# A change to a kernel

A Trainium2 kernel in raw Bass. Each change is traced through the code before it is run; then its result is given, and at the end why.

## The inputs

From the reference program:

~~~python
D_MODEL = 1024
BATCH = 1
SEQ = 256
DEPTH = 2
ATTN_HEADS = 8
HEAD_DIM = 64
ATTN_WIDTH = ATTN_HEADS * HEAD_DIM
LRU_BLOCKS = 8
LRU_BLOCK_W = 64
LRU_WIDTH = LRU_BLOCKS * LRU_BLOCK_W
MIX_WIDTH = ATTN_WIDTH + LRU_WIDTH
IN_COLS = 3 * ATTN_WIDTH + 2 * LRU_WIDTH
DILATED_PAIRS = ((128, 1), (512, 4), (2048, 16))
Q_BLOCK = 128
ROT_DIM = HEAD_DIM // 4
ROPE_THETA = 500000.0
ATTN_SCALE = 1.0 / math.sqrt(HEAD_DIM)
NEG_INF = -1e30
CONV_W = 4
LRU_C = 8.0
D_FF = 3584
N_EXPERTS = 8
TOP_K = 2
N_DENSE = (DEPTH + 1) // 2
N_MOE = DEPTH // 2
RMS_EPS = 1e-6
kernel_name = "hymba_dilated_rglru_moe_trunk"
_drawn_inputs = setup_inputs
def setup_inputs(seed: int = 0) -> dict:
    key = jax.random.key(seed)
    ks = jax.random.split(key, 26)
    f32 = jnp.float32
    def nrm(k, shape, fan_in):
        return jax.random.normal(k, shape, f32) * (fan_in ** -0.5)
    def gain(k, shape):
        return 1.0 + 0.02 * jax.random.normal(k, shape, f32)
    x = jax.random.normal(ks[0], (BATCH, SEQ, D_MODEL), f32)
    offset = jax.random.randint(ks[1], (BATCH, 1), 0, 4096, dtype=jnp.int32)
    positions = (offset + jnp.arange(SEQ, dtype=jnp.int32)[None, :]).astype(jnp.int32)
    u = jax.random.uniform(ks[2], (DEPTH, LRU_WIDTH), f32, 0.9, 0.999)
    a0 = u ** (1.0 / LRU_C)
    lru_lambda = jnp.log(a0) - jnp.log1p(-a0)
    return {
        "x": x,
        "positions": positions,
        "pre_mix_g": gain(ks[3], (DEPTH, D_MODEL)),
        "w_in": nrm(ks[4], (DEPTH, D_MODEL, IN_COLS), D_MODEL),
        "conv_w": nrm(ks[5], (DEPTH, CONV_W, LRU_WIDTH), CONV_W),
        "conv_b": 0.02 * jax.random.normal(ks[6], (DEPTH, LRU_WIDTH), f32),
        "w_rgate": nrm(ks[7], (DEPTH, LRU_BLOCKS, LRU_BLOCK_W, LRU_BLOCK_W), LRU_BLOCK_W),
        "b_rgate": 0.02 * jax.random.normal(ks[8], (DEPTH, LRU_WIDTH), f32),
        "w_igate": nrm(ks[9], (DEPTH, LRU_BLOCKS, LRU_BLOCK_W, LRU_BLOCK_W), LRU_BLOCK_W),
        "b_igate": 0.02 * jax.random.normal(ks[10], (DEPTH, LRU_WIDTH), f32),
        "lru_lambda": lru_lambda,
        "attn_out_g": gain(ks[11], (DEPTH, ATTN_WIDTH)),
        "lru_out_g": gain(ks[12], (DEPTH, LRU_WIDTH)),
        "w_out": nrm(ks[13], (DEPTH, MIX_WIDTH, D_MODEL), MIX_WIDTH),
        "post_mix_g": gain(ks[14], (DEPTH, D_MODEL)),
        "pre_ffn_g": gain(ks[15], (DEPTH, D_MODEL)),
        "post_ffn_g": gain(ks[16], (DEPTH, D_MODEL)),
        "dense_w_gate": nrm(ks[17], (N_DENSE, D_MODEL, D_FF), D_MODEL),
        "dense_w_up": nrm(ks[18], (N_DENSE, D_MODEL, D_FF), D_MODEL),
        "dense_w_down": nrm(ks[19], (N_DENSE, D_FF, D_MODEL), D_FF),
        "router_w": nrm(ks[20], (N_MOE, D_MODEL, N_EXPERTS), D_MODEL),
        "moe_w_gate": nrm(ks[21], (N_MOE, N_EXPERTS, D_MODEL, D_FF), D_MODEL),
        "moe_w_up": nrm(ks[22], (N_MOE, N_EXPERTS, D_MODEL, D_FF), D_MODEL),
        "moe_w_down": nrm(ks[23], (N_MOE, N_EXPERTS, D_FF, D_MODEL), D_FF),
    }
def setup_inputs(seed=0):
    import zlib
    import numpy as np
    out = dict(_drawn_inputs(seed))
    spreads = {}
    factors = {'b_rgate': 8.0, 'b_igate': 8.0}
    for name, (base, spread) in spreads.items():
        noise = np.random.default_rng([zlib.crc32(name.encode()), seed]).standard_normal(out[name].shape)
        drawn = base * np.exp(spread * noise) if base else spread * noise
        out[name] = __import__('jax').numpy.asarray(drawn.astype(out[name].dtype))
    for name, factor in factors.items():
        out[name] = (out[name] * factor).astype(out[name].dtype)
    return out
~~~

## The kernel

This version passes the check below. Parts that the changes do not touch are left out, as marked.

~~~python
from contextlib import ExitStack
import math
import numpy as np
import concourse.bass as bass
from concourse import mybir
F32 = mybir.dt.float32
F32R = mybir.dt.float32r
I32 = mybir.dt.int32
ALU = mybir.AluOpType
ACT = mybir.ActivationFunctionType
AX_X = mybir.AxisListType.X
P = 128
T = 256
TT = T // P
D = 1024
DK = D // P
LAYERS = 2
HEADS, DH = 8, 64
AW = HEADS * DH
LW = 512
LJ = LW // P
ROT = DH // 4
HALF = ROT // 2
TAPS = 4
FF = 3584
EXPERTS = 8
EPS = 1e-6
NEG = -1e30
SCALE = 1.0 / math.sqrt(DH)
UCOLS = 2048
HCOLS = UCOLS // 2
RING = 7
AHEAD = 7
FC = UCOLS // DK
NCH = FF // FC
FPC = FC // P
EC = 512
ENC = FF // EC
ETC = EC // P
C = 128
NCHUNK = -(-T // C)
NCAND = (NCHUNK - 1) * EXPERTS
NEXTRA = (2 * T - 1) // C
NITEM = EXPERTS + NEXTRA
IN_ORDER = [6, 7, 8, 9, 0, 1, 2, 3, 4, 5]
OUT_ORDER = [2, 3, 0, 1]
def dense_units():
    order = [("gate", 0), ("up", 0)]
    for c in range(1, NCH):
        order += [("gate", c), ("up", c), ("down", c - 1)]
    return order + [("down", NCH - 1)]
def expert_units():
    def two(kind, c):
        return [(kind, c, 0), (kind, c, 1)]
    order = two("gate", 0) + two("up", 0)
    for c in range(1, ENC):
        order += two("gate", c) + two("up", c) + two("down", c - 1)
    return order + two("down", ENC - 1)
DENSE_UNITS = dense_units()
EXPERT_UNITS = expert_units()
NEU = len(EXPERT_UNITS)
PRE = []
# ... lines 63 to 67 left out
NPRE = len(PRE)
assert NEU % RING == 0 and (2 * NEU) % AHEAD == 0
PRE_AT = {u: n for n, u in enumerate(PRE)}
PARAM_COLS = [("conv_w", LAYERS * LJ * TAPS),
# ... lines 72 to 74 left out
CONST_COLS = [("ident", P), ("tri", P), ("iota", P), ("mask", T), ("inv_freq", HALF),
              ("first", EXPERTS), ("chunk0", NCAND), ("cand_e", NCAND), ("nth", NEXTRA)]
def columns(table):
    at, out = 0, {}
    for name, n in table:
        out[name] = (at, at + n)
        at += n
    return out, at
PAR, NPAR = columns(PARAM_COLS)
CON, NCON = columns(CONST_COLS)
# ... lines 85 to 87 left out
    def put(name, v):
        a, b = CON[name]
        c[:, a:b] = v
# ... lines 91 to 103 left out
PRE_MIX, ATTN, POST_MIX, PRE_FFN, POST_FFN = range(5)
def stat(layer, which, tt):
    return (layer * 5 + which) * TT + tt
def build(nc, x, positions, consts, params, gains, gate_blocks, in_units, out_units,
          dense_gate, dense_up, dense_down, moe_gate, moe_up, moe_down, out):
    with ExitStack() as ctx:
        def sb(name, shape, dt=F32):
            return ctx.enter_context(nc.sbuf_tensor(name, shape, dt))
        def sem(name):
            return ctx.enter_context(nc.semaphore(name))
# ... lines 114 to 116 left out
        xs = sb("xs", [P, TT, D])
        hn = sb("hn", [P, TT, D])
        hT_hi = sb("hT_hi", [P, DK, T], F32R)
        hT_lo = sb("hT_lo", [P, DK, T], F32R)
        gain = sb("gain", [P, 3, D])
# ... lines 122 to 145 left out
        rstd = sb("rstd", [P, 10 * LAYERS])
# ... lines 147 to 161 left out
        def flat(t):
            return t[:, :, :].rearrange("p a b -> p (a b)")
        v_at = hn[:, :, 0:AW]
# ... lines 165 to 177 left out
        y_sum = qk
        q_hi, k_hi = act_hi, act_lo
        q_lo, k_lo = hT_lo[:, 0:LJ, :], hT_hi[:, 0:LJ, :]
        psum = ctx.enter_context(nc.psum_tensor("psum", [P, 8, 512], F32))
        ps = [psum[:, i, :] for i in range(8)]
        NORM_BANKS = (0, 1, 6, 7)
        def cc(name, a=None, b=None):
            lo, hi = CON[name]
            return con[:, lo + (a or 0):(lo + b) if b is not None else hi]
        def pc(name, i):
            lo, _ = PAR[name]
            return par[:, lo + i:lo + i + 1]
        ident = cc("ident")
# ... lines 191 to 200 left out
        half_done = sem("half_done")
# ... lines 202 to 205 left out
        hn_ready = sem("hn_ready")
# ... lines 207 to 230 left out
        v_evac = sem("v_evac")
# ... lines 232 to 248 left out
        silu_ready = sem("silu_ready")
# ... lines 250 to 266 left out
        tok_hi_ready = sem("tok_hi_ready")
        tok_ready = sem("tok_ready")
        ye_ready = sem("ye_ready")
        comb_ready = sem("comb_ready")
# ... lines 271 to 275 left out
        def _(sync):
            sync.dma_start(xs[:, 0, :], x[0]).then_inc(x_loaded[0], 16)
            sync.dma_start(xs[:, 1, :], x[1]).then_inc(x_loaded[1], 16)
            sync.dma_start(gain[:, 0, :], gains[0:1].partition_broadcast(P)).then_inc(pre_gain_loaded, 16)
            sync.dma_start(con[:, :], consts).then_inc(consts_loaded, 16)
            sync.dma_start(par[:, :], params).then_inc(params_loaded, 16)
# ... lines 282 to 293 left out
            def item_loads(item, expert, units=EXPERT_UNITS):
                for n, (kind, c, i) in enumerate(units):
                    sync.wait_ge(lo_ready, item * (2 * NEU) + 2 * (NPRE + n - RING + 1))
                    sync.dma_start(ring[:, (NPRE + n) % RING, :],
                                   source_e[kind][expert, 2 * c + i]).then_inc(unit_loaded[(NPRE + n) % RING], 16)
# ... lines 299 to 307 left out
            for tt in range(TT):
                sync.wait_ge(x_updated, TT * (2 * LAYERS - 1) + tt + 1)
                sync.dma_start(out[tt], xs[:, tt, :]).then_inc(stored, 16)
            sync.wait_ge(stored, 16 * TT)
        @block.gpsimd
# ... lines 313 to 328 left out
        def _(pe):
            def product(dst, stationary, moving, start, stop):
                s_hi, s_lo = stationary
                m_hi, m_lo = moving
                pe.matmul(dst, s_hi, m_hi, start=start, stop=False)
                pe.matmul(dst, s_hi, m_lo, start=False, stop=False)
                return pe.matmul(dst, s_lo, m_hi, start=False, stop=stop)
            def half_at(h):
                return w_hi[:, h % AHEAD, :], w_lo[:, h % AHEAD, :]
            def cols(w, lo, n, width):
                return lambda k: tuple(v[:, k * width + lo:k * width + lo + n] for v in w)
            def hT(k, a=0, b=T):
                return hT_hi[:, k, a:b], hT_lo[:, k, a:b]
            def norm_transposes(layer, which):
                n = 2 * layer + (which == PRE_FFN)
                if n == 0:
                    pe.wait_ge(consts_loaded, 16)
                for tt in range(TT):
                    pe.wait_ge(hn_ready, TT * n + tt + 1)
                    for b, bank in enumerate(NORM_BANKS):
                        for k in (2 * b, 2 * b + 1):
                            mm = pe.transpose(ps[bank][:, (k % 2) * T + tt * P:(k % 2) * T + tt * P + P],
                                              hn[:, tt, k * P:(k + 1) * P], ident)
                        if tt == TT - 1:
                            mm.then_inc(norm_tr, 1)
            def norm_wait(layer, which, s):
                pe.wait_ge(hT_ready, 4 * (2 * layer + (which == PRE_FFN)) + 2 * (s + 1))
            def channels(n, bank, layer=None):
                for s in range(2):
                    if layer is not None:
                        norm_wait(layer, PRE_MIX, s)
                    pe.wait_ge(lo_ready, 2 * n + s + 1)
                    for j in range(2):
                        w = cols(half_at(2 * n + s), j * P, P, FC)
                        for k in range(4):
                            mm = product(ps[bank + j][:, 0:T], w(k), hT(4 * s + k),
                                         start=(s == 0 and k == 0), stop=(s == 1 and k == 3))
                    mm.then_inc(half_done, 1)
            def tokens(n, bank, at, halves=(0, 1)):
                for s in halves:
                    pe.wait_ge(lo_ready, 2 * n + s + 1)
                    w = cols(half_at(2 * n + s), 0, FC, FC)
                    for tt in range(TT):
                        for k in range(4):
                            mm = product(ps[bank + tt][:, at * FC:(at + 1) * FC],
                                         hT(4 * s + k, tt * P, (tt + 1) * P), w(k),
                                         start=(s == 0 and k == 0), stop=(s == 1 and k == 3))
                    mm.then_inc(half_done, 1)
            def last_rows(n, stationary):
                pe.wait_ge(lo_ready, 2 * n + 2)
                for tt in range(TT):
                    for s in range(2):
                        for half in range(2):
                            w = cols(half_at(2 * n + s), half * 512, 512, D)(0)
                            mm = product(ps[2 + 2 * tt + half], stationary(s, tt), w, start=False, stop=(s == 1))
                        if tt == TT - 1:
                            mm.then_inc(half_done, 1)
                    if tt == 0:
                        mm.then_inc(tile0_done, 1)
# ... lines 388 to 426 left out
                def scores(h):
                    if h >= 2:
                        pe.wait_ge(masked_ready, HEADS * layer + h - 1)
                    lo = (h % 2) * DH
                    def q(a, b):
                        return q_hi[lo:lo + DH, h // 2, a:b], q_lo[lo:lo + DH, h // 2, a:b]
                    def k(a, b):
                        return k_hi[lo:lo + DH, h // 2, a:b], k_lo[lo:lo + DH, h // 2, a:b]
                    product(ps[h % 2][:, 0:P], q(0, P), k(0, P), start=True, stop=True)
                    product(ps[h % 2][:, P:3 * P], q(P, T), k(0, T), start=True, stop=True).then_inc(scores_ready, 1)
                def turn(h):
                    pe.wait_ge(probs_ready, HEADS * layer + h + 1)
                    if h >= 2:
                        pe.wait_ge(probsT_ready, HEADS * layer + h - 1)
                    for b in range(3):
                        mm = pe.transpose(ps[4 + h % 2][:, b * P:(b + 1) * P], probs[:, h % 2, b * P:(b + 1) * P], ident)
                    mm.then_inc(probs_tr, 1)
                def weigh(h):
                    pe.wait_ge(probsT_ready, HEADS * layer + h + 1)
                    if h == 0:
                        pe.wait_ge(v_evac, layer + 1)
                    d = slice(h * DH, (h + 1) * DH)
                    pT = probsT[:, h % 2, :]
                    pe.matmul(ps[6][:, d], pT[:, 0:P], v_at[:, 0, d], start=True, stop=True)
                    pe.matmul(ps[7][:, d], pT[:, P:2 * P], v_at[:, 0, d], start=True, stop=False)
                    pe.matmul(ps[7][:, d], pT[:, 2 * P:3 * P], v_at[:, 1, d],
                              start=False, stop=True).then_inc(pv_done, 1)
# ... lines 454 to 460 left out
                def project(n, s, k):
                    pe.wait_ge(lo_ready, 2 * n + s + 1)
                    for tt in range(TT):
                        for half in range(2):
                            w = cols(half_at(2 * n + s), half * 512, 512, D)(0)
                            mm = product(ps[2 + 2 * tt + half], hT(k, tt * P, (tt + 1) * P), w,
                                         start=(k == LJ), stop=False)
                    mm.then_inc(half_done, 1)
# ... lines 469 to 484 left out
            def dense():
                norm_transposes(0, PRE_FFN)
                for n, (kind, c) in enumerate(DENSE_UNITS):
# ... lines 488 to 498 left out
                    for s in range(2):
# ... lines 500 to 510 left out
                        else:
                            at = T * (kind == "up")
                            for f in range(FPC):
                                w = cols(half_at(2 * n + s), f * P, P, FC)
                                for k in range(4):
                                    mm = product(ps[bank + f][:, at:at + T], w(k), hT(4 * s + k),
                                                 start=(s == 0 and k == 0), stop=(s == 1 and k == 3))
                        mm.then_inc(half_done, 1)
            mixer(0)
            dense()
# ... lines 521 to 537 left out
            pe.matmul(ps[4][:, 2 * EXPERTS:3 * EXPERTS], ones[:, :], mask_te[:, 0, :], start=True, stop=False)
            pe.matmul(ps[4][:, 2 * EXPERTS:3 * EXPERTS], ones[:, :], mask_te[:, 1, :],
                      start=False, stop=True).then_inc(slots_mm, 1)
            def gather(b):
                for k in range(4):
                    for tt in range(TT):
                        mm = pe.matmul(ps[b][:, k * C:(k + 1) * C],
                                       hn[:, tt, (4 * b + k) * P:(4 * b + k + 1) * P], pick[:, tt, :],
                                       start=(tt == 0), stop=(tt == TT - 1))
                mm.then_inc(gathered, 1)
            pe.wait_ge(pick_ready, 1)
            gather(0)
            gather(1)
            pe.wait_ge(routed, 1)
            extras = pe.value_load(extra_i[0:1, 0:1], min_val=0, max_val=NEXTRA)
            with pe.Fori(0, extras + EXPERTS) as item:
                def turn_prod(c):
                    pe.wait_ge(prod_ready, item * ENC + (NCH + c + 1))
                    for f in range(ETC):
                        mm = pe.transpose(ps[6][:, f * C:(f + 1) * C], prod[:, c % 2, f * P:(f + 1) * P], ident)
                    mm.then_inc(prod_tr, 1)
                for n, (kind, c, i) in enumerate(EXPERT_UNITS):
                    if (kind, c) == ("gate", 0):
                        pe.wait_ge(tok_ready, item * 2 + (i + 1))
                    if (kind, c, i) == ("gate", 1, 0):
                        pe.wait_ge(comb_added, item * 4 + 1)
                    if (kind, c, i) == ("up", c, 0) and c >= 1:
                        turn_prod(c - 1)
                    if (kind, c, i) == ("down", ENC - 2, 1):
                        pe.wait_ge(silu_ready, item * ENC + (NCH + ENC))
                        pe.wait_ge(pick_ready, item + 2)
                        gather(0)
                        turn_prod(ENC - 1)
                    if kind == "down" and i == 0:
                        pe.wait_ge(act_ready, item * ENC + (NCH + c + 1))
                    for s in range(2):
                        h = 2 * (NPRE + n) + s
                        pe.wait_ge(lo_ready, item * (2 * NEU) + (h + 1))
                        if kind == "down":
                            f = 2 * i + s
# ... lines 578 to 582 left out
                        else:
                            w = cols(half_at(h), 0, EC, EC)
                            for k in range(2):
                                kk = 4 * i + 2 * s + k
                                mm = product(ps[2 * (c % 2) + (kind == "up")], hT(kk, 0, C), w(k),
                                             start=(kk == 0), stop=(kk == DK - 1))
                        mm.then_inc(half_done, 1)
                    if (kind, c, i) == ("down", 0, 1):
                        pe.wait_ge(pick_g_ready, item + 1)
                        for tt in range(TT):
                            mm = pe.transpose(ps[7][:, tt * P:(tt + 1) * P], pick_g[:, tt, :], ident)
                        mm.then_inc(pick_tr, 1)
                gather(1)
                pe.wait_ge(pick_gT_ready, item + 1)
                pe.wait_ge(ye_ready, item + 1)
                for o, bank in enumerate((2, 3, 6, 7)):
                    tt, half = o // 2, o % 2
                    pe.matmul(ps[bank], pick_gT[:, tt * P:(tt + 1) * P],
                              ye[:, half * 512:(half + 1) * 512], start=True, stop=True).then_inc(comb_ready, 1)
        @block.scalar
        def _(act):
            act.dma_start(pos_i[:, :], positions).then_inc(pos_loaded, 16)
            def load_layer(layer):
                if layer == 0:
                    act.wait_ge(cleared, 2)
                else:
                    act.wait_ge(gates_mm, LJ * layer)
                act.dma_start(gain[:, 1:3, :], gains[LAYERS * 2 + 2 * layer:LAYERS * 2 + 2 * layer + 2]
                              .partition_broadcast(P)).then_inc(gain_loaded, 16)
                for h in range(2):
                    act.dma_start(blocks[h * 64:(h + 1) * 64, :, :, h * 64:(h + 1) * 64],
                                  gate_blocks[layer, h]).then_inc(blocks_loaded[h], 16)
            def load_pre_gain(n):
                act.wait_ge(hn_ready, TT * n)
                act.dma_start(gain[:, 0, :], gains[n:n + 1].partition_broadcast(P)).then_inc(pre_gain_loaded, 16)
            split_next = [0]
            def split_hi(h, item=None):
                n = h // 2
                loaded, done = 16 * (n // RING + 1), h - AHEAD + 1
                if item is not None:
                    loaded, done = item * (16 * NEU // RING) + loaded, item * (2 * NEU) + done
                if h % 2 == 0:
                    act.wait_ge(unit_loaded[n % RING], loaded)
                if h >= AHEAD:
                    act.wait_ge(half_done, done)
                act.activation(w_hi[:, h % AHEAD, :], ring[:, n % RING, (h % 2) * HCOLS:(h % 2 + 1) * HCOLS],
                               ACT.Copy).then_inc(hi_ready, 1)
            def keep_up(units, halves=AHEAD):
                while split_next[0] < 2 * units + halves:
                    split_hi(split_next[0])
                    split_next[0] += 1
            def sumsq(r, rows):
                if r >= 1:
                    act.wait_ge(sumsq_ready, r)
                act.activation(junk[:, 0:rows.free_size()], rows, ACT.Square,
                               accum_out=ssq[:, r:r + 1]).then_inc(sumsq_ready, 1)
            def sumsq_x(layer, which):
                for tt in range(TT):
                    s = 2 * layer + (which == PRE_FFN)
                    if s == 0:
                        act.wait_ge(x_loaded[tt], 16)
                    else:
                        act.wait_ge(x_updated, TT * (s - 1) + tt + 1)
                    sumsq(stat(layer, which, tt), xs[:, tt, :])
            def tokens_of(tt):
                return psum[:, 2 + 2 * tt:4 + 2 * tt, :].rearrange("p a b -> p (a b)")
            def norm_hi(layer, which):
                n = 2 * layer + (which == PRE_FFN)
                for b, bank in enumerate(NORM_BANKS):
                    if n == 0 and b == 2:
                        keep_up(0, 1)
                    act.wait_ge(norm_tr, 4 * n + b + 1)
                    act.activation(hT_hi[:, 2 * b:2 * b + 2, :], ps[bank].rearrange("p (a t) -> p a t", a=2),
                                   ACT.Copy).then_inc(hT_hi_ready, 1)
            def small_functions():
                act.wait_ge(params_loaded, 16)
                a, b = PAR["router_w"]
                act.activation(rw_hi[:, :, :], par[:, a:b].rearrange("p (k e) -> p k e", k=DK),
                               ACT.Copy).then_inc(rw_hi_ready, 1)
                act.wait_ge(angles_ready, 1)
                act.activation(cs[:, :, :, :], small[:, 2:4, :, :], ACT.Sin).then_inc(cs_ready, 1)
                act.wait_ge(explam_ready, 1)
                act.activation(sp[:, 1, :], sp[:, 0, :], ACT.Exp, scale=-1.0).then_inc(explam_ready, 1)
            sumsq_x(0, PRE_MIX)
            def mixer(layer):
# ... lines 668 to 674 left out
                for i in range(2):
                    act.wait_ge(half_done, 2 * (first + i + 1))
                    act.activation(u_pad[:, 2 * i:2 * i + 2, TAPS - 1:], psum[:, 2 * i:2 * i + 2, 0:T],
                                   ACT.Copy).then_inc(u_evac, 1)
                    keep_up(first + i + 1)
                for i in range(2):
                    act.wait_ge(half_done, 2 * (first + i + 3))
                    act.activation(lru_g[:, 2 * i:2 * i + 2, :], psum[:, 4 + 2 * i:6 + 2 * i, 0:T],
                                   ACT.Gelu_apprx_tanh).then_inc(gelu_ready, 1)
# ... lines 684 to 709 left out
                               scale=1.0 / LW).then_inc(rmsR_ready, 1)
                for i, (bank, hi) in enumerate(((4, q_hi), (6, k_hi))):
                    act.wait_ge(qk_tr, 4 * layer + 2 * (i + 1))
                    act.activation(hi[:, :, :],
                                   psum[:, bank:bank + 2, :].rearrange("p b (a t) -> p (b a) t", a=2),
                                   ACT.Copy).then_inc(qkT_hi_ready, 1)
                act.wait_ge(half_done, 2 * (first + 10))
                act.activation(v_at, psum[:, 2:4, :], ACT.Copy).then_inc(v_evac, 1)
                for h in range(HEADS):
                    if h == 5:
                        act.wait_ge(mixR_f32, layer + 1)
                        act.activation(hT_hi[:, LJ:DK, :], lru_y[:, :, :], ACT.Copy).then_inc(mixR_hi, 1)
                    act.wait_ge(masked_ready, HEADS * layer + h + 1)
                    for tt, c in enumerate((slice(0, P), slice(P, 3 * P))):
                        ins = act.activation(probs[:, h % 2, c], masked[:, h % 2, c], ACT.Exp, scale=SCALE,
                                             bias=negmax[:, h % 2, 2 + tt:3 + tt], accum_out=den[:, h, tt:tt + 1])
                    ins.then_inc(probs_ready, 1)
                for tt in range(TT):
                    act.wait_ge(o_ready, TT * layer + tt + 1)
                    sumsq(stat(layer, ATTN, tt), o_at[:, tt, :])
                keep_up(first + 10)
                keep_up(first + 11)
                for b in range(2):
                    act.wait_ge(o_tr, 2 * layer + b + 1)
# ... lines 734 to 740 left out
                sumsq(stat(layer, POST_MIX, 0), tokens_of(0))
                act.wait_ge(half_done, 2 * (first + 14))
                sumsq(stat(layer, POST_MIX, 1), tokens_of(1))
                sumsq_x(layer, PRE_FFN)
# ... lines 745 to 750 left out
            for n, (kind, c) in enumerate(DENSE_UNITS):
                if kind == "up":
                    act.wait_ge(half_done, 2 * (n0 + n + 1))
                    bank = (0, 6)[c % 2]
                    act.activation(silu[:, c % 2, :].rearrange("p (f t) -> p f t", f=FPC), psum[:, bank:bank + 2, 0:T],
                                   ACT.Silu).then_inc(silu_ready, 1)
                if n + 1 < len(DENSE_UNITS):
                    keep_up(n0 + n + 1)
                if kind == "up":
                    act.wait_ge(prod_ready, c + 1)
                    act.activation(act_hi[:, FPC * (c % 2):FPC * (c % 2 + 1), :],
                                   prod[:, c % 2, :].rearrange("p (f t) -> p f t", f=FPC),
                                   ACT.Copy).then_inc(act_hi_ready, 1)
            act.wait_ge(tile0_done, 2)
            sumsq(stat(0, POST_FFN, 0), tokens_of(0))
            act.wait_ge(half_done, 2 * (n0 + len(DENSE_UNITS)))
            sumsq(stat(0, POST_FFN, 1), tokens_of(1))
            sumsq_x(1, PRE_MIX)
            mixer(1)
            act.wait_ge(top_diff, 1)
            act.activation(top[:, 3, :], top[:, 2, :], ACT.Exp).then_inc(exp_diff, 1)
            def tok_hi(first, banks=(0, 1)):
                for b in banks:
                    act.wait_ge(gathered, first + (b + 1))
                    act.activation(hT_hi[:, 4 * b:4 * b + 4, 0:C], ps[b].rearrange("p (k c) -> p k c", k=4),
                                   ACT.Copy).then_inc(tok_hi_ready, 1)
            tok_hi(0)
            act.wait_ge(routed, 1)
            extras = act.value_load(extra_i[0:1, 0:1], min_val=0, max_val=NEXTRA)
            with act.Fori(0, extras + EXPERTS) as item:
                def turned_hi(c):
                    act.wait_ge(prod_tr, item * ENC + (c + 1))
                    act.activation(act_hi[:, :, (c % 2) * P:(c % 2 + 1) * P], ps[6].rearrange("p (f c) -> p f c", f=ETC),
                                   ACT.Copy).then_inc(act_hi_ready, 1)
                for n, (kind, c, i) in enumerate(EXPERT_UNITS):
                    if kind == "up" and i == 1:
                        act.wait_ge(half_done, item * (2 * NEU) + 2 * (NPRE + n + 1))
                        act.activation(silu[:, c % 2, :], ps[2 * (c % 2)], ACT.Silu).then_inc(silu_ready, 1)
                    if kind == "gate" and i == 1 and c >= 1:
                        turned_hi(c - 1)
                    if (kind, c, i) == ("down", ENC - 2, 0):
                        turned_hi(ENC - 1)
                    if (kind, c, i) == ("down", ENC - 1, 0):
                        tok_hi(item * 2 + 2, (0,))
                    if (kind, c, i) == ("down", 0, 1):
                        act.wait_ge(pick_tr, item + 1)
                        act.activation(pick_gT, ps[7][:, 0:T], ACT.Copy).then_inc(pick_gT_ready, 1)
                    if (kind, c, i) == ("down", ENC - 1, 1):
                        act.wait_ge(half_done, item * (2 * NEU) + 2 * (NPRE + NEU))
                        act.activation(ye, psum[:, 4:6, :].rearrange("p a b -> p (a b)"),
                                       ACT.Copy).then_inc(ye_ready, 1)
                    for s in range(2):
                        split_hi(2 * (NPRE + n) + s + AHEAD, item)
                tok_hi(item * 2 + 2, (1,))
            for tt in range(TT):
                act.wait_ge(comb_added, (extras + EXPERTS) * 4 + (2 * tt - 1))
                sumsq(stat(1, POST_FFN, tt), y_sum[:, tt, :])
        @block.vector
        def _(dve):
            links = [0]
            def link(ins):
                links[0] += 1
                ins.then_inc(dve_chain, 1)
                dve.wait_ge(dve_chain, links[0])
            split_next = [0]
            def split_lo(h, item=None):
                ready = h + 1 if item is None else item * (2 * NEU) + (h + 1)
                dve.wait_ge(hi_ready, ready)
                dve.tensor_tensor(w_lo[:, h % AHEAD, :],
                                  ring[:, (h // 2) % RING, (h % 2) * HCOLS:(h % 2 + 1) * HCOLS],
                                  w_hi[:, h % AHEAD, :].bitcast(F32), ALU.subtract).then_inc(lo_ready, 1)
            def keep_up(units, halves=AHEAD):
                while split_next[0] < 2 * units + halves:
                    split_lo(split_next[0])
                    split_next[0] += 1
            def minus(dst, value, hi):
                return dve.tensor_tensor(dst, value, hi.bitcast(F32), ALU.subtract)
            dve.memset(ones[:, :], 1.0).then_inc(cleared, 1)
# ... lines 829 to 854 left out
            def router_lo():
                dve.wait_ge(rw_hi_ready, 1)
                a, b = PAR["router_w"]
                minus(rw_lo[:, :, :], par[:, a:b].rearrange("p (k e) -> p k e", k=DK), rw_hi[:, :, :])
            la, lb = PAR["lru_lambda"]
            lam = par[:, la:lb]
            def softplus_start():
                dve.wait_ge(params_loaded, 16)
                dve.scalar_tensor_tensor(out=sp[:, 0, :], in0=lam, scalar=-1.0, in1=lam, op0=ALU.mult,
                                         op1=ALU.max).then_inc(explam_ready, 1)
# ... lines 865 to 881 left out
            def normalise(layer, which):
                n = 2 * layer + (which == PRE_FFN)
                dve.wait_ge(pre_gain_loaded, 16 * (n + 1))
                for tt in range(TT):
                    r = stat(layer, which, tt)
                    dve.wait_ge(rstd_ready, r + 1)
                    dve.scalar_tensor_tensor(out=hn[:, tt, :], in0=xs[:, tt, :], scalar=rstd[:, r:r + 1],
                                             in1=gain[:, 0, :], op0=ALU.mult, op1=ALU.mult).then_inc(hn_ready, 1)
                for b, bank in enumerate(NORM_BANKS):
                    if n == 0 and b == 2:
                        keep_up(0, 1)
                    dve.wait_ge(hT_hi_ready, 4 * n + b + 1)
                    minus(hT_lo[:, 2 * b:2 * b + 2, :], ps[bank].rearrange("p (a t) -> p a t", a=2),
                          hT_hi[:, 2 * b:2 * b + 2, :]).then_inc(hT_ready, 1)
            def post_norm(layer, which, src):
                dve.wait_ge(gain_loaded, 16 * (layer + 1))
                g = 1 + (which == POST_FFN)
                for tt in range(TT):
                    r = stat(layer, which, tt)
                    if src is from_banks:
                        dve.wait_ge(sumsq_ready, r + 1)
                    link(dve.tensor_tensor(hn[:, tt, :], src(tt), gain[:, g, :], ALU.mult))
                    dve.wait_ge(rstd_ready, r + 1)
                    dve.scalar_tensor_tensor(out=xs[:, tt, :], in0=hn[:, tt, :], scalar=rstd[:, r:r + 1],
                                             in1=xs[:, tt, :], op0=ALU.mult, op1=ALU.add).then_inc(x_updated, 1)
            def from_banks(tt):
                return psum[:, 2 + 2 * tt:4 + 2 * tt, :].rearrange("p a b -> p (a b)")
# ... lines 909 to 979 left out
                def mask_head(h):
                    dve.wait_ge(scores_ready, HEADS * layer + h + 1)
                    if h >= 2:
                        dve.wait_ge(probs_ready, HEADS * layer + h - 1)
                    dve.tensor_tensor_reduce(masked[:, h % 2, 0:P], ps[h % 2][:, 0:P], cc("mask", P, T), 1.0, 3 * NEG,
                                             ALU.add, ALU.max, negmax[:, h % 2, 0:1])
                    link(dve.tensor_tensor_reduce(masked[:, h % 2, P:3 * P], ps[h % 2][:, P:3 * P], cc("mask"), 1.0,
                                                  3 * NEG, ALU.add, ALU.max, negmax[:, h % 2, 1:2]))
                    dve.tensor_scalar(negmax[:, h % 2, 2:4], negmax[:, h % 2, 0:2], -SCALE, None,
                                      ALU.mult).then_inc(masked_ready, 1)
                def turned(h):
                    dve.wait_ge(probs_tr, HEADS * layer + h + 1)
                    if h >= 2:
                        dve.wait_ge(pv_done, HEADS * layer + h - 1)
                    dve.tensor_copy(probsT[:, h % 2, :], ps[4 + h % 2][:, 0:3 * P]).then_inc(probsT_ready, 1)
# ... lines 995 to 1045 left out
            for n, (kind, c) in enumerate(DENSE_UNITS):
                if kind == "up":
                    bank = (0, 6)[c % 2]
                    dve.wait_ge(silu_ready, c + 1)
                    two = [v[:, c % 2, :].rearrange("p (f t) -> p f t", f=FPC) for v in (prod, silu)]
                    dve.tensor_tensor(two[0], two[1], psum[:, bank:bank + 2, T:2 * T], ALU.mult).then_inc(prod_ready, 1)
                if n + 1 < len(DENSE_UNITS):
                    keep_up(n0 + n + 1)
                if kind == "up":
                    f = slice(FPC * (c % 2), FPC * (c % 2 + 1))
                    dve.wait_ge(act_hi_ready, c + 1)
                    minus(act_lo[:, f, :], two[0], act_hi[:, f, :]).then_inc(act_ready, 1)
            post_norm(0, POST_FFN, from_banks)
            dve.wait_ge(x_updated, TT * 2)
# ... lines 1060 to 1066 left out
            def col(i):
                return top[:, i, :].unsqueeze(2).to_broadcast([P, TT, EXPERTS])
            first = cc("first").unsqueeze(1).to_broadcast([P, TT, EXPERTS])
            def one_hot(logits, best, dst):
                link(dve.tensor_reduce(top[:, best, :], logits, AX_X, ALU.max))
                link(dve.tensor_tensor(lg[:, 4, :, :], logits, col(best), ALU.is_equal))
                link(dve.tensor_tensor(lg[:, 4, :, :], lg[:, 4, :, :], first, ALU.mult))
                link(dve.tensor_reduce(top[:, 4, :], lg[:, 4, :, :], AX_X, ALU.max))
                link(dve.tensor_tensor(dst, lg[:, 4, :, :], col(4), ALU.is_equal))
# ... lines 1076 to 1088 left out
            def one_hots(dst, item, gated, done):
                for tt in range(TT):
                    g = item_gate[:, tt, bass.ds(item, 1)] if gated else None
                    ins = dve.tensor_scalar(dst[:, tt, :], cc("iota", 0, C), item_slot[:, tt, bass.ds(item, 1)], g,
                                            ALU.is_equal, *([ALU.mult] if gated else []))
                ins.then_inc(done, 1)
            one_hots(pick, 0, False, pick_ready)
            def tok_lo(first, banks=(0, 1)):
                for b in banks:
                    dve.wait_ge(tok_hi_ready, first + (b + 1))
                    minus(hT_lo[:, 4 * b:4 * b + 4, 0:C], ps[b].rearrange("p (k c) -> p k c", k=4),
                          hT_hi[:, 4 * b:4 * b + 4, 0:C]).then_inc(tok_ready, 1)
            def by_chunk(v):
                return v.rearrange("p (m e) -> p m e", e=EXPERTS)
            chunks = [P, NCHUNK - 1, EXPERTS]
            link(dve.tensor_tensor(by_chunk(cand[:, 0, :]), cnt[:, :].unsqueeze(1).to_broadcast(chunks),
                                   by_chunk(cc("chunk0")), ALU.is_gt))
# ... lines 1106 to 1139 left out
            with dve.Fori(0, extras + EXPERTS) as item:
                def turned_lo(c):
                    dve.wait_ge(act_hi_ready, item * ENC + (NCH + c + 1))
                    minus(act_lo[:, :, (c % 2) * P:(c % 2 + 1) * P], ps[6].rearrange("p (f c) -> p f c", f=ETC),
                          act_hi[:, :, (c % 2) * P:(c % 2 + 1) * P]).then_inc(act_ready, 1)
                for n, (kind, c, i) in enumerate(EXPERT_UNITS):
                    if kind == "up" and i == 1:
                        dve.wait_ge(silu_ready, item * ENC + (NCH + c + 1))
                        dve.tensor_tensor(prod[:, c % 2, :], silu[:, c % 2, :], ps[2 * (c % 2) + 1],
                                          ALU.mult).then_inc(prod_ready, 1)
                    if kind == "gate" and i == 1 and c >= 1:
                        turned_lo(c - 1)
                    if (kind, c, i) == ("gate", 1, 0):
                        dve.wait_ge(gathered, item * 2 + 2)
                        one_hots(pick_g, item, True, pick_g_ready)
                    if (kind, c, i) == ("gate", 3, 0):
                        one_hots(pick, item + 1, False, pick_ready)
                    if (kind, c, i) == ("down", ENC - 2, 0):
                        turned_lo(ENC - 1)
                    if (kind, c, i) == ("down", ENC - 1, 0):
                        tok_lo(item * 2 + 2, (0,))
                    for s in range(2):
                        split_lo(2 * (NPRE + n) + s + AHEAD, item)
                tok_lo(item * 2 + 2, (1,))
                for o, bank in enumerate((2, 3, 6, 7)):
                    tt, half = o // 2, o % 2
                    dst = y_sum[:, tt, half * 512:(half + 1) * 512]
                    dve.wait_ge(comb_ready, item * 4 + (o + 1))
                    dve.tensor_tensor(dst, dst, ps[bank], ALU.add).then_inc(comb_added, 1)
            dve.wait_ge(comb_added, (extras + EXPERTS) * 4 + 1)
            post_norm(1, POST_FFN, lambda tt: y_sum[:, tt, :])
def kernel(**inputs):
# ... lines 1172 to 1175 left out
    def per_partition(v, pieces):
        return v.reshape(LAYERS, pieces, P).transpose(2, 0, 1).reshape(P, LAYERS * pieces)
# ... lines 1178 to 1181 left out
    def columns_in_units(w):
        n, _, cols = w.shape
        return keep(w.reshape(n, DK, P, cols // FC, FC).transpose(0, 3, 2, 1, 4).reshape(n, cols // FC, P, UCOLS))
    def rows_in_units(w):
        n, rows, _ = w.shape
        return keep(w.reshape(n, rows // 256, 2, P, D).transpose(0, 1, 3, 2, 4).reshape(n, rows // 256, P, UCOLS))
    def columns_in_half_units(w):
        n, _, cols = w.shape
        w = w.reshape(n, 2, 4, P, cols // EC, EC).transpose(0, 4, 1, 3, 2, 5)
        return keep(w.reshape(n, 2 * cols // EC, P, UCOLS))
    def gate_block(w):
        return w.reshape(LAYERS, LJ, 2, 64, 64).transpose(0, 2, 3, 1, 4)
# ... lines 1194 to 1211 left out
    args = {n: nc.dram_tensor(n, v.shape, mybir.dt.from_np(v.dtype), kind="ExternalInput").ap()
            for n, v in arrays.items()}
    args["out"] = nc.dram_tensor("out", (TT, P, D), F32, kind="ExternalOutput").ap()
# ... lines 1215 to 1218 left out
~~~

## The check

Each version is built for the chip and then run in the instruction-level simulator with its race detector on. The run must end, and the outputs must be finite and agree with the reference within bounds. A version can fail by a data race, a semaphore race, a deadlock, NaN or inf, wrong values, a read of memory that it has not written, or a refusal by the build. The simulator fills memory that was never written with NaN and refuses most reads of bytes that still belong to an earlier tile.

## Change 1, to the kernel above

~~~diff
--- before.py
+++ after.py
@@ -181,6 +181,7 @@
         psum = ctx.enter_context(nc.psum_tensor("psum", [P, 8, 512], F32))
         ps = [psum[:, i, :] for i in range(8)]
         NORM_BANKS = (0, 1, 6, 7)
+        TOKEN_BANKS = (7, 3)
         def cc(name, a=None, b=None):
             lo, hi = CON[name]
             return con[:, lo + (a or 0):(lo + b) if b is not None else hi]
@@ -344,8 +345,9 @@
                 if n == 0:
                     pe.wait_ge(consts_loaded, 16)
                 for tt in range(TT):
-                    pe.wait_ge(hn_ready, TT * n + tt + 1)
                     for b, bank in enumerate(NORM_BANKS):
+                        if b % 2 == 0:
+                            pe.wait_ge(hn_ready, 2 * (TT * n + tt) + b // 2 + 1)
                         for k in (2 * b, 2 * b + 1):
                             mm = pe.transpose(ps[bank][:, (k % 2) * T + tt * P:(k % 2) * T + tt * P + P],
                                               hn[:, tt, k * P:(k + 1) * P], ident)
@@ -541,7 +543,7 @@
             def gather(b):
                 for k in range(4):
                     for tt in range(TT):
-                        mm = pe.matmul(ps[b][:, k * C:(k + 1) * C],
+                        mm = pe.matmul(ps[TOKEN_BANKS[b]][:, k * C:(k + 1) * C],
                                        hn[:, tt, (4 * b + k) * P:(4 * b + k + 1) * P], pick[:, tt, :],
                                        start=(tt == 0), stop=(tt == TT - 1))
                 mm.then_inc(gathered, 1)
@@ -563,11 +565,12 @@
                         pe.wait_ge(comb_added, item * 4 + 1)
                     if (kind, c, i) == ("up", c, 0) and c >= 1:
                         turn_prod(c - 1)
-                    if (kind, c, i) == ("down", ENC - 2, 1):
-                        pe.wait_ge(silu_ready, item * ENC + (NCH + ENC))
+                    if (kind, c, i) == ("down", ENC - 2, 0):
                         pe.wait_ge(pick_ready, item + 2)
                         gather(0)
+                    if (kind, c, i) == ("down", ENC - 1, 0):
                         turn_prod(ENC - 1)
+                        gather(1)
                     if kind == "down" and i == 0:
                         pe.wait_ge(act_ready, item * ENC + (NCH + c + 1))
                     for s in range(2):
@@ -592,11 +595,12 @@
                         for tt in range(TT):
                             mm = pe.transpose(ps[7][:, tt * P:(tt + 1) * P], pick_g[:, tt, :], ident)
                         mm.then_inc(pick_tr, 1)
-                gather(1)
                 pe.wait_ge(pick_gT_ready, item + 1)
                 pe.wait_ge(ye_ready, item + 1)
                 for o, bank in enumerate((2, 3, 6, 7)):
                     tt, half = o // 2, o % 2
+                    if bank == TOKEN_BANKS[1]:
+                        pe.wait_ge(tok_ready, item * 2 + 4)
                     pe.matmul(ps[bank], pick_gT[:, tt * P:(tt + 1) * P],
                               ye[:, half * 512:(half + 1) * 512], start=True, stop=True).then_inc(comb_ready, 1)
         @block.scalar
@@ -613,7 +617,7 @@
                     act.dma_start(blocks[h * 64:(h + 1) * 64, :, :, h * 64:(h + 1) * 64],
                                   gate_blocks[layer, h]).then_inc(blocks_loaded[h], 16)
             def load_pre_gain(n):
-                act.wait_ge(hn_ready, TT * n)
+                act.wait_ge(hn_ready, 2 * TT * n)
                 act.dma_start(gain[:, 0, :], gains[n:n + 1].partition_broadcast(P)).then_inc(pre_gain_loaded, 16)
             split_next = [0]
             def split_hi(h, item=None):
@@ -713,8 +717,6 @@
                     act.activation(hi[:, :, :],
                                    psum[:, bank:bank + 2, :].rearrange("p b (a t) -> p (b a) t", a=2),
                                    ACT.Copy).then_inc(qkT_hi_ready, 1)
-                act.wait_ge(half_done, 2 * (first + 10))
-                act.activation(v_at, psum[:, 2:4, :], ACT.Copy).then_inc(v_evac, 1)
                 for h in range(HEADS):
                     if h == 5:
                         act.wait_ge(mixR_f32, layer + 1)
@@ -724,6 +726,9 @@
                         ins = act.activation(probs[:, h % 2, c], masked[:, h % 2, c], ACT.Exp, scale=SCALE,
                                              bias=negmax[:, h % 2, 2 + tt:3 + tt], accum_out=den[:, h, tt:tt + 1])
                     ins.then_inc(probs_ready, 1)
+                    if h == 0:
+                        act.wait_ge(half_done, 2 * (first + 10))
+                        act.activation(v_at, psum[:, 2:4, :], ACT.Copy).then_inc(v_evac, 1)
                 for tt in range(TT):
                     act.wait_ge(o_ready, TT * layer + tt + 1)
                     sumsq(stat(layer, ATTN, tt), o_at[:, tt, :])
@@ -772,7 +777,7 @@
             def tok_hi(first, banks=(0, 1)):
                 for b in banks:
                     act.wait_ge(gathered, first + (b + 1))
-                    act.activation(hT_hi[:, 4 * b:4 * b + 4, 0:C], ps[b].rearrange("p (k c) -> p k c", k=4),
+                    act.activation(hT_hi[:, 4 * b:4 * b + 4, 0:C], ps[TOKEN_BANKS[b]].rearrange("p (k c) -> p k c", k=4),
                                    ACT.Copy).then_inc(tok_hi_ready, 1)
             tok_hi(0)
             act.wait_ge(routed, 1)
@@ -788,10 +793,11 @@
                         act.activation(silu[:, c % 2, :], ps[2 * (c % 2)], ACT.Silu).then_inc(silu_ready, 1)
                     if kind == "gate" and i == 1 and c >= 1:
                         turned_hi(c - 1)
-                    if (kind, c, i) == ("down", ENC - 2, 0):
+                    if (kind, c, i) == ("down", ENC - 2, 1):
+                        tok_hi(item * 2 + 2, (0,))
                         turned_hi(ENC - 1)
                     if (kind, c, i) == ("down", ENC - 1, 0):
-                        tok_hi(item * 2 + 2, (0,))
+                        tok_hi(item * 2 + 2, (1,))
                     if (kind, c, i) == ("down", 0, 1):
                         act.wait_ge(pick_tr, item + 1)
                         act.activation(pick_gT, ps[7][:, 0:T], ACT.Copy).then_inc(pick_gT_ready, 1)
@@ -801,7 +807,6 @@
                                        ACT.Copy).then_inc(ye_ready, 1)
                     for s in range(2):
                         split_hi(2 * (NPRE + n) + s + AHEAD, item)
-                tok_hi(item * 2 + 2, (1,))
             for tt in range(TT):
                 act.wait_ge(comb_added, (extras + EXPERTS) * 4 + (2 * tt - 1))
                 sumsq(stat(1, POST_FFN, tt), y_sum[:, tt, :])
@@ -885,8 +890,9 @@
                 for tt in range(TT):
                     r = stat(layer, which, tt)
                     dve.wait_ge(rstd_ready, r + 1)
-                    dve.scalar_tensor_tensor(out=hn[:, tt, :], in0=xs[:, tt, :], scalar=rstd[:, r:r + 1],
-                                             in1=gain[:, 0, :], op0=ALU.mult, op1=ALU.mult).then_inc(hn_ready, 1)
+                    for d in (slice(0, D // 2), slice(D // 2, D)):
+                        dve.scalar_tensor_tensor(out=hn[:, tt, d], in0=xs[:, tt, d], scalar=rstd[:, r:r + 1],
+                                                 in1=gain[:, 0, d], op0=ALU.mult, op1=ALU.mult).then_inc(hn_ready, 1)
                 for b, bank in enumerate(NORM_BANKS):
                     if n == 0 and b == 2:
                         keep_up(0, 1)
@@ -1096,7 +1102,7 @@
             def tok_lo(first, banks=(0, 1)):
                 for b in banks:
                     dve.wait_ge(tok_hi_ready, first + (b + 1))
-                    minus(hT_lo[:, 4 * b:4 * b + 4, 0:C], ps[b].rearrange("p (k c) -> p k c", k=4),
+                    minus(hT_lo[:, 4 * b:4 * b + 4, 0:C], ps[TOKEN_BANKS[b]].rearrange("p (k c) -> p k c", k=4),
                           hT_hi[:, 4 * b:4 * b + 4, 0:C]).then_inc(tok_ready, 1)
             def by_chunk(v):
                 return v.rearrange("p (m e) -> p m e", e=EXPERTS)
@@ -1154,13 +1160,13 @@
                         one_hots(pick_g, item, True, pick_g_ready)
                     if (kind, c, i) == ("gate", 3, 0):
                         one_hots(pick, item + 1, False, pick_ready)
-                    if (kind, c, i) == ("down", ENC - 2, 0):
+                    if (kind, c, i) == ("down", ENC - 2, 1):
+                        tok_lo(item * 2 + 2, (0,))
                         turned_lo(ENC - 1)
                     if (kind, c, i) == ("down", ENC - 1, 0):
-                        tok_lo(item * 2 + 2, (0,))
+                        tok_lo(item * 2 + 2, (1,))
                     for s in range(2):
                         split_lo(2 * (NPRE + n) + s + AHEAD, item)
-                tok_lo(item * 2 + 2, (1,))
                 for o, bank in enumerate((2, 3, 6, 7)):
                     tt, half = o // 2, o % 2
                     dst = y_sum[:, tt, half * 512:(half + 1) * 512]
~~~

### Trace

**Step 1. The diff, in order.**
- `TOKEN_BANKS = (7, 3)` is new. Gathered tokens move from PSUM banks 0 and 1 to 7 and 3.
- `norm_transposes`: `hn_ready` waits twice per tt, at b = 0 and b = 2, with doubled counts.
- `gather` writes `ps[TOKEN_BANKS[b]]`.
- PE loop: `gather(0)` moves to ("down",5,0) and the `silu_ready` wait goes. `turn_prod(6)` and `gather(1)` move to ("down",6,0); the trailing `gather(1)` goes.
- PE combine: a `tok_ready` wait of item*2+4 before bank 3.
- `load_pre_gain`: wait of 2*TT*n.
- ACT mixer: the `v_at` copy moves from before head 0 to after head 0's probs.
- `tok_hi`/`tok_lo` read the new banks. In both loops (0,) and turned(6) sit at ("down",5,1), and (1,) at ("down",6,0).
- `normalise`: two instructions of 512 columns per tt, each incrementing `hn_ready`.

**Step 2. `hn_ready` counts.** Each normalise now gives 4 increments. For n=0, PE waits 1, 2 (tt=0) and 3, 4 (tt=1); for n=1 it waits 5 to 8; for n=3, 13 to 16. b=0,1 read k=0..3, columns 0..511, the first slice; b=2,3 read columns 512..1023. Counts and bytes match. `load_pre_gain(n)` waits 4n, after every half of normalise n-1 has read `gain[:, 0, :]`. The two DVE instructions write disjoint columns and read no output of each other, and the `rstd_ready` wait stays in front of both. Their operands are SBUF slices with a [P,1] scalar, of equal width 512, so legal. Whether a left-out line also waits on `hn_ready` cannot be seen.

**Step 3. Moved `v_at` copy.** Can head 0 need it? ACT runs `masked_ready` for h=0, probs 0, then waits `half_done` 2*(first+10) and copies. In the code before, ACT passed that `half_done` wait before any probs, so PE reaches it without probs. `weigh(0)` waits `v_evac` layer+1 before reading `v_at`. `turn(0)` needs only `probs_ready`, now given before the copy. ACT blocks for head 1 on `masked_ready`; `scores(1)` has no wait on probs. Could banks 2 and 3 be rewritten early? `project` also writes 4 and 5, the banks of `turn`, so it belongs after the heads; its call site is left out. The h==5 write of `hT_hi[:, LJ:DK]` still follows ACT's wait on `half_done`. Whether a left-out DVE line waits on `v_evac` before head 0's mask is not visible.

**Step 4. First gathers.** Bank 7 was last seen as NORM_BANKS b=3; its ACT reader leads to `hT_hi_ready` and then the DVE `minus`, which precedes `one_hots(pick, 0, ...)` on DVE, whose `pick_ready` PE waits for. Bank 3 was read as `from_banks(0)` and `tokens_of(0)`; both feed `x_updated` or `rstd`, from which hn was made. Visible routing uses bank 4; lines 521-537 are left out. `tok_hi(0)` waits `gathered` 1 and 2 and reads 7 and 3, the same banks as written.

**Step 5. Early trips of item 0.** gate 0 writes bank 0 and up 0 bank 1, after `tok_ready` 1 and 2. gate 1 writes bank 2, up 1 writes bank 3 (2*1+1). Does up 1 overwrite unread tokens? `tok_ready` 2 was waited for at ("gate",0,1), so both readers of bank 3 are done. Bank 7 receives the `pick_g` transposes at ("down",0,1), also after that wait.

**Step 6. `gather(0)` at ("down",5,0).** ENC is 7, so this follows up 6. Does ACT's `pick_gT` copy still read bank 7? The copy is at ("down",0,1). Later ACT silu instructions lead through `silu_ready` and `prod_ready` to `turn_prod(5)`, which PE passed at ("up",6,0); the Trainium skill's PSUM page gives ScalarE a strict FIFO queue, so the read is finished. `pick_ready` item+2 is given at DVE ("gate",3,0). The last reads of hT are in up 6, ahead of the gather on PE, whose matmuls complete in program order per the skill's TensorE page. So `tok_hi`, after `gathered` item*2+3, overwrites hT safely.

**Step 7. `turn_prod(6)` and a possible cycle.** ACT at ("down",5,1) waits `prod_tr` for c=6, which PE now issues at ("down",6,0), later than ACT's position. Does PE need ACT or DVE to get there? ("down",5,1) needs halves 2N and 2N+1. The split in iteration n covers 2n+7 and 2n+8, so 2N+1 came from iteration N-3 and 2N from N-4. `act_ready` for c=5 was met by `turned_lo(5)` at ("gate",6,1). PE therefore finishes unit N, waits `prod_ready` for c=6 (DVE at ("up",6,1)), and transposes. ACT and DVE then supply `act_ready` for c=6, which PE awaits after `gather(1)`. At ("down",6,0) ACT waits `gathered` item*2+4, issued before PE's `act_ready` wait. No cycle.

Bank 6 held c=5; its DVE read precedes `act_ready` c=5, waited for at ("down",5,0). act slot 0 held c=4; down 4 is finished, since ACT has waited for later `half_done` counts.

**Step 8. `gather(1)` in bank 3.** Up 5 was there; `turn_prod(5)` waited for its `prod_ready`, so the DVE read is over. c=6 uses banks 0 and 1. The gather's start flag clears bank 3 only; the down partial sums are read from banks 4 and 5.

**Step 9. Removed `silu_ready` wait.** It guarded bank 0 against `gather(0)`. Bank 0's next write is gate 0 of the next item, after `turn_prod(6)` waited `prod_ready`, itself after silu. Bank 1's DVE read is covered by the same count.

**Step 10. Combine and later items.** `tok_ready` is 2 before the loop's additions, as the item 0 waits of 1 and 2 require, then +2 per item: item*2+4 means both halves of this item were read. For item 0 that is 4, for item 3 it is 10. The tokens for item+1 are then in hT, so bank 3 and, later in queue order, bank 7 may be overwritten. Bank 2's last reader was silu 5; bank 6 is covered by `act_ready` c=6. DVE meets `tok_lo` before its combine adds, so the wait cannot stall. The next item's ("gate",1,0) waits `comb_added` item*4+1, covering banks 2, 3, 6 and 7.

**Step 11. Waits that leaned on the old position.** DVE rewrites `pick_g` after `gathered` item*2+2; `gather(1)` still follows the `pick_g` transposes of that item, and `pick` is rewritten later still. `ye` and `pick_gT` are rewritten behind `half_done` and `pick_tr`, which follow the earlier combine on PE. On the last item `one_hots(pick, item+1)` keeps its old index.

**Step 12. Weighing.** No fault follows from the printed lines. The riskiest access is the write of banks 3 and 7 by the gathers beside the combine, closed by `pe.wait_ge(tok_ready, item * 2 + 4)`. What remains is left-out uses of `hn_ready` and `v_evac`. The forecast is a pass.

Verdict before the run: it passes the check (chance of passing: 87 in 100).

### Result

The version passed the check.

## Why change 1 passed

A near version failed with a data race:

~~~text
PsumBankConflict: PSUM bank conflict (core 0): PE WRITE(psum) and the earlier DVE READ(psum) both use PSUM bank 3, partitions 0-31, and nothing orders them: the earlier instruction is DVE instruction #613 and engine PE is only synchronized with DVE instructions through #610.
Prior Instruction I-7712 : DVE TensorTensor wait:S[tok_hi_ready]>=R[DVE_tmp_7709] out=[dt.float32r@hT_lo_set+1024:[[2048, 128], [256, 4], [1, 128]]] in=[dt.float32@psum_set+1536:[[4096, 128], [1, 512]], dt.float32@hT_hi_set+1024:[[2048, 128], [256, 4], [1, 128]]] op=AluOpType.subtract  update:S[tok_ready]++1
[cut]
~~~

From that version to this one:

~~~diff
--- before.py
+++ after.py
@@ -600,4 +600,6 @@
                 for o, bank in enumerate((2, 3, 6, 7)):
                     tt, half = o // 2, o % 2
+                    if bank == TOKEN_BANKS[1]:
+                        pe.wait_ge(tok_ready, item * 2 + 4)
                     pe.matmul(ps[bank], pick_gT[:, tt * P:(tt + 1) * P],
                               ye[:, half * 512:(half + 1) * 512], start=True, stop=True).then_inc(comb_ready, 1)
~~~

The change could most easily have broken where the combine matmuls write bank 3. `TOKEN_BANKS = (7, 3)` puts the second half of the next item's tokens there, and the combine loop runs over `(2, 3, 6, 7)`. On DVE, `tok_lo(item * 2 + 2, (1,))` reads bank 3 at ("down", 6, 0). `pe.wait_ge(tok_ready, item * 2 + 4)` holds PE until that read is done.

The near version lacks only this wait. Its message names the pair: a PE write and DVE #613, a subtract that reads `psum_set+1536` (bank 3, as 3*512) and updates `tok_ready`. PE was synchronized with DVE only through #610. That is likely `turned_lo(6)`, which gives the last `act_ready` PE waits for: two `split_lo` instructions follow it, then the read. `ye_ready` and `pick_gT_ready` come from ACT and say nothing about this DVE read.

Bank 7 was already covered: `tok_lo(..., (0,))` stands before `turned_lo(ENC - 1)` on DVE. In the kernel before the change the tokens lay in banks 0 and 1, which the combine never writes.

The rule comes from the message and from the Trainium skill's PSUM page: accesses by two engines to one bank and quadrant need a semaphore between them.

On a chip. No chip run of this version is shown, and a pass in the simulator leaves that open.

The trace in hindsight. The forecast was right. Step 10 decided it: item*2+4 is reached only after both token halves of the item are read, 4 for item 0 and 10 for item 3.

Step 12 is false in "the write of banks 3 and 7 by the gathers beside the combine, closed by". That wait comes after both gathers in PE's order. It guards the combine matmul into bank 3, as step 10 had it. The gather into bank 3 is closed by `prod_ready` for chunk 5 (step 8).

Steps 2, 3 and 4 left doubts on unprinted lines. The pass settles for the simulator the unseen uses of `hn_ready` and `v_evac`, and the unseen routing lines.

To carry over. When a value moves to a PSUM bank that a later matmul also writes, find the wait on the writing engine that covers the value's last reader on each other engine; a wait on a different engine's semaphore need not cover it.
